# A change to a kernel

A Trainium2 kernel in Tile for eight cores. Each change is traced through the code before it is run; then its result is given, and at the end why.

## The inputs

From the reference program:

~~~python
D_MODEL = 2048
BATCH = 1
SEQ = 256
DEPTH = 1
CHUNK = 64
Q_BLOCK = 128
D_MIX = D_MODEL
A_HEADS = 8
A_DK = 64
A_DV = 2 * A_DK
A_WIDTH = A_HEADS * A_DV
B_HEADS = 4
B_WIDTH = D_MIX - A_WIDTH
B_DV = B_WIDTH // B_HEADS
B_DK = B_DV // 2
GATE_RANK = 16
GATE_TAU = 16.0
N_BUCKETS = 32
MAX_DISTANCE = 256
N_GROUPS = 4
EXPERTS_PER_GROUP = 8
N_EXPERTS = N_GROUPS * EXPERTS_PER_GROUP
TOP_K = 2
D_EXPERT = D_MODEL // 4
MOE_BLOCK = 128
EPS = 1e-6
NEG_INF = -1e30
SZ_QA = A_HEADS * 2 * A_DK
SZ_KA = A_HEADS * 2 * A_DK
SZ_VA = A_WIDTH
SZ_QB = B_HEADS * B_DK
SZ_KB = B_HEADS * B_DK
SZ_VB = B_WIDTH
SZ_RB = B_WIDTH
SZ_ZB = GATE_RANK
D_IN = SZ_QA + SZ_KA + SZ_VA + SZ_QB + SZ_KB + SZ_VB + SZ_RB + SZ_ZB
kernel_name = "hybrid_diffattn_gla_hmoe_block"
_drawn_inputs = setup_float32
def setup_float32(seed: int = 0) -> dict:
    key = jax.random.key(0)
    ks = jax.random.split(key, 26)
    f32 = jnp.float32
    nrm = lambda k, shape, s: jax.random.normal(k, shape, f32) * s
    gain = lambda k, shape: 1.0 + 0.05 * jax.random.normal(k, shape, f32)
    D, L = D_MODEL, DEPTH
    return {
        "x": nrm(ks[0], (BATCH, SEQ, D), 1.0),
        "c": nrm(ks[1], (BATCH, D), 1.0),
        "rel_bias": nrm(ks[2], (N_BUCKETS, A_HEADS), 0.5),
        "w_ada": nrm(ks[3], (L, D, 6 * D), 0.5 * D ** -0.5),
        "b_ada": nrm(ks[4], (L, 6 * D), 0.02),
        "g_pre_mix": gain(ks[5], (L, D)),
        "g_post_mix": gain(ks[6], (L, D)),
        "w_in": nrm(ks[7], (L, D, D_IN), D ** -0.5),
        "w_alpha": nrm(ks[8], (L, GATE_RANK, B_HEADS * B_DK), GATE_RANK ** -0.5),
        "b_alpha": nrm(ks[9], (L, B_HEADS * B_DK), 0.1),
        "lam_q1": nrm(ks[10], (L, A_DK), 0.1),
        "lam_k1": nrm(ks[11], (L, A_DK), 0.1),
        "lam_q2": nrm(ks[12], (L, A_DK), 0.1),
        "lam_k2": nrm(ks[13], (L, A_DK), 0.1),
        "g_sub_a": gain(ks[14], (L, A_DV)),
        "g_norm_b": gain(ks[15], (L, B_DV)),
        "w_out": nrm(ks[16], (L, D_MIX, D), D_MIX ** -0.5),
        "g_pre_ffn": gain(ks[17], (L, D)),
        "g_post_ffn": gain(ks[18], (L, D)),
        "w_router_g": nrm(ks[19], (L, D, N_GROUPS), D ** -0.5),
        "b_router_g": nrm(ks[20], (L, N_GROUPS), 0.01),
        "w_router_e": nrm(ks[21], (L, D, N_EXPERTS), D ** -0.5),
        "b_router_e": nrm(ks[22], (L, N_EXPERTS), 0.01),
        "w1": nrm(ks[23], (L, N_EXPERTS, D, D_EXPERT), D ** -0.5),
        "w3": nrm(ks[24], (L, N_EXPERTS, D, D_EXPERT), D ** -0.5),
        "w2": nrm(ks[25], (L, N_EXPERTS, D_EXPERT, D), D_EXPERT ** -0.5),
    }
def setup_float32(seed=0):
    import zlib
    import numpy as np
    out = dict(_drawn_inputs(seed))
    spreads = {}
    factors = {'lam_q1': 4.51, 'g_post_ffn': 3.868, 'b_router_g': 8.0, 'b_router_e': 3.975}
    for name, (base, spread) in spreads.items():
        noise = np.random.default_rng([zlib.crc32(name.encode()), seed]).standard_normal(out[name].shape)
        drawn = base * np.exp(spread * noise) if base else spread * noise
        out[name] = __import__('jax').numpy.asarray(drawn.astype(out[name].dtype))
    for name, factor in factors.items():
        out[name] = (out[name] * factor).astype(out[name].dtype)
    return out
def setup_inputs():
    return {k: jnp.asarray(v).astype(jnp.bfloat16) for k, v in setup_float32(0).items()}
~~~

## The kernel

This version passes the check below.

~~~python
import numpy as np
from concourse import mybir
import concourse.bass as bass
A = mybir.AluOpType
AF = mybir.ActivationFunctionType
AX = mybir.AxisListType
BF = mybir.dt.bfloat16
F16 = mybir.dt.float16
F32 = mybir.dt.float32
NP_BF = mybir.dt.np(mybir.dt.bfloat16) if hasattr(mybir.dt, "np") else None
G8 = [list(range(8))]
CAP = 64
NBIG = 8
PAD = 73
EPS = 1e-6
def input_shard_spec():
    all8 = ("core_a", "core_b", "hbm")
    quad = ("core_b", "hbm")
    return {
        "w1": (None, all8, None, None),
        "w3": (None, all8, None, None),
        "w2": (None, all8, None, None),
        "w_out": (None, all8, None),
        "rel_bias": (None, quad),
        "w_alpha": (None, None, quad),
        "b_alpha": (None, quad),
    }
def _bucket(rel):
    nb, mx = 16, 8
    n = np.abs(rel)
    nf = np.maximum(n, 1).astype(np.float32)
    large = mx + (np.log(nf / np.float32(mx)) / np.float32(np.log(256 / mx)) * np.float32(nb - mx)).astype(np.int32)
    large = np.minimum(large, nb - 1)
    return np.where(rel > 0, nb, 0) + np.where(n < mx, n, large)
def _constants():
    p = np.arange(128)
    eye = np.eye(128, dtype=np.float32)
    upper = (p[:, None] < p[None, :]).astype(np.float32)
    ones = np.ones((128, 128), np.float32)
    same = (p[:, None] // 64) == (p[None, :] // 64)
    rev = ((p[:, None] > p[None, :]) & same).astype(np.float32) / 16.0
    ind = np.stack([(p // 64 == n).astype(np.float32) / 16.0 for n in range(2)], 1)
    c16 = np.concatenate([eye, upper, ones, rev, ind, eye[::-1]], 1).astype(np.float16)
    blk = (p[:, None] // 4 == p[None, :] // 4).astype(np.float32)
    iota = np.broadcast_to(np.arange(CAP, dtype=np.float32), (128, CAP))
    c32 = np.concatenate([blk, iota], 1).astype(np.float16)
    u = np.arange(384) - 256
    oh = np.zeros((32, 384), np.float32)
    oh[_bucket(u), np.arange(384)] = -1.0
    flag = np.zeros((8, 128, 2), np.float32)
    flag[:4, :, 0] = 1.0
    flag[4:, :, 1] = 1.0
    return c16, c32, oh.astype(np.float16), flag
def kernel(tc, ins, outs):
    nc = tc.nc
    PE, V, S, Q, GP = nc.tensor, nc.vector, nc.scalar, nc.sync, nc.gpsimd
    c16n, c32n, ohn, flagn = _constants()
    c16d = nc.inline_tensor(c16n, name="c16d")
    c32d = nc.inline_tensor(c32n, name="c32d")
    ohd = nc.inline_tensor(ohn, name="ohd")
    flagd = nc.inline_tensor(flagn, name="flagd")
    biasd = nc.dram_tensor("bias_skew", [2 * 384], BF)
    S.preload_act_table_set("natural_log_exp_and_others")
    from contextlib import ExitStack
    with ExitStack() as es:
        pool = es.enter_context(tc.sbuf_pool(name="keep", bufs=1))
        big = es.enter_context(tc.sbuf_pool(name="big", bufs=NBIG))
        pp = es.enter_context(tc.psum_pool(name="pp", bufs=8))
        xhp = es.enter_context(tc.sbuf_pool(name="xhp", bufs=1))
        cur = [pool]
        early = ExitStack()
        late = ExitStack()
        epool = early.enter_context(tc.sbuf_pool(name="early", bufs=1))
        def K(name, shape, dt):
            return pool.tile(shape, dt, name=name)
        def T(name, shape, dt, tag=None, bufs=None):
            return cur[0].tile(shape, dt, name=name, tag=tag or name, bufs=bufs)
        cur[0] = epool
        def B(name, shape, dt=BF):
            return big.tile(shape, dt, name=name, tag="big")
        def P(name, shape, dt=F32):
            return pp.tile(shape, dt, name=name, tag="ps")
        xh = xhp.tile([128, 2, 4096], F16, name="xh", tag="xh")
        xs = xh[:, 1].bitcast(BF).rearrange("p (c f) -> p c f", c=2)
        c16 = K("c16", [128, 642], F16)
        rowc = T("rowc", [16, 128], BF)
        rv = lambda nm: ins[nm][0].rearrange("(r f) -> r f", f=128)
        Q.dma_start(out=rowc[:], in_=rv("c"))
        Q.dma_start(out=c16[:], in_=c16d[:])
        Q.dma_start(out=xs, in_=ins["x"][0].rearrange("(c p) f -> p c f", p=128))
        rows = T("rows", [67, 128], BF)
        rowb = T("rowb", [12, 128], BF)
        relb = T("relb", [32, 2], BF)
        GP.dma_start(out=relb[:], in_=ins["rel_bias"][:, :])
        oh = T("oh", [32, 384], F16)
        GP.dma_start(out=oh[:], in_=ohd[:])
        for i, nm in enumerate(("g_pre_mix", "g_post_mix", "g_pre_ffn", "g_post_ffn")):
            GP.dma_start(out=rows[16 * i : 16 * i + 16, :], in_=rv(nm))
        GP.dma_start(out=rows[64:65, :], in_=ins["g_sub_a"][:, :])
        GP.dma_start(out=rows[65:67, :], in_=rv("g_norm_b"))
        pid = nc.sync.partition_id()
        gpid = nc.gpsimd.partition_id()
        hist = []
        def dep(i, on):
            tc.add_manual_dep(
                i.ins, on.ins.name,
                mybir.DependencyInfo(mybir.DependencyClass.Sync, mybir.DependencyReason.DATA),
                reason="throttle",
            )
        def wdma(out, in_, small=False):
            i = Q.dma_start(out=out, in_=in_)
            back = 4 if small else 2
            if len(hist) >= back:
                dep(i, hist[-back])
            hist.append(i)
            return i
        Q.dma_start(
            out=rowb[:],
            in_=ins["b_ada"][0].rearrange("(j f) -> j f", j=6)[:, bass.ds(pid * 256, 256)].rearrange("j (b f) -> j b f", f=128),
        )
        wada = ins["w_ada"][0].rearrange("(k p) (j f) -> p k j f", p=128, j=6)
        wa1 = B("wa1", [128, 2, 16, 256])
        for j in range(2):
            Q.dma_start(out=wa1[:, j], in_=wada[:, :, j, bass.ds(pid * 256, 256)])
        c32 = K("c32", [128, 256 + CAP], F32)
        flag = K("flag", [128, 2], F32)
        GP.dma_start(out=flag[:], in_=flagd[bass.ds(gpid, 1)].rearrange("a p f -> (a p) f"))
        isb = Q.snap(pid // 4)
        r4 = nc.s_assert_within(Q.snap(pid - isb * 4), 0, 3)
        stp = nc.s_assert_within(Q.snap((256 - isb * 128) * r4), 0, 768)
        off0 = nc.s_assert_within(Q.snap(stp + isb * 3072), 0, 3456)
        off1 = nc.s_assert_within(Q.snap(stp + 128 + isb * 3456), 128, 3968)
        off2 = nc.s_assert_within(Q.snap(1024 + r4 * 256 + isb * 3072), 1024, 4864)
        off3 = nc.s_assert_within(Q.snap(2048 + r4 * 256 + isb * 3072), 2048, 5888)
        ident = c16[:, 0:128]
        upper = c16[:, 128:256]
        ones16 = c16[:, 256:384]
        revm = c16[:, 384:512]
        indm = c16[:, 512:514]
        flip = c16[:, 514:642]
        ident32 = c32[:, 0:128]
        blk4 = c32[:, 128:256]
        iota = c32[:, 256 : 256 + CAP]
        w_in = ins["w_in"][0].rearrange("(k p) f -> p k f", p=128)
        wibt = B("wib", [128, 8192])
        wib = wibt[:, 0 : 16 * 272].rearrange("p (k f) -> p k f", k=16)
        Q.dma_start(out=wib[:, :, 256:272], in_=w_in[:, :, 6144:6160])
        Q.dma_start(out=wib[:, :, 0:256], in_=w_in[:, :, bass.ds(off3, 256)])
        idb = K("idb", [128, 128], BF)
        V.tensor_copy(idb[:], ident)
        psc = P("psc", [128, 16], BF)
        PE.transpose(psc[:, :], rowc[:, :], idb[0:16, 0:16])
        cT = T("cT", [128, 16], F32)
        V.tensor_copy(cT[:], psc[:])
        cT = cT[:]
        sg = T("sg", [128, 16], F32)
        V.tensor_scalar_max(sg[:], cT, -80.0)
        S.activation(sg[:], sg[:], AF.Exp, scale=-1.0)
        V.tensor_scalar_add(sg[:], sg[:], 1.0)
        V.reciprocal(sg[:], sg[:])
        sc = T("sc", [128, 16], F16)
        V.tensor_mul(sc[:], sg[:], cT)
        psb_ = P("psb_", [128, 12], BF)
        PE.transpose(psb_[:, :], rowb[:, :], idb[0:12, 0:12])
        bada = K("bada", [128, 12], F32)
        V.tensor_copy(bada[:], psb_[:])
        bada1, bada2 = bada[:, 0:4], bada[:, 4:12]
        bvs = T("bvs", [2, 384], BF)
        bt0 = T("bt0", [128, 2, 128], BF)
        bt1 = T("bt1", [128, 2, 256], BF)
        GP.memset(bt0[64:128, :, 64:128], 1e30)
        GP.memset(bt1[64:128, :, 192:256], 1e30)
        st = T("st", [128, 2], F32)
        xn = xh[:, 0].rearrange("p (c f) -> p c f", c=2)
        S.activation(xn[:, 0, :], xs[:, 0, :], AF.Square, accum_out=st[:, 0:1])
        V.scalar_tensor_tensor(
            out=xn[:, 1, :], in0=xs[:, 1, :], scalar=1.0, in1=xs[:, 1, :], op0=A.mult, op1=A.mult, accum_out=st[:, 1:2]
        )
        def rstd(out, ss, n, name):
            V.tensor_scalar(out=out, in0=ss, scalar1=1.0 / n, scalar2=EPS, op0=A.mult, op1=A.add)
            S.activation(out, out, AF.Ln)
            S.activation(out, out, AF.Exp, scale=-0.5)
        rx = T("rx", [128, 2], F32)
        rstd(rx[:], st[:], 2048, "rx")
        for c in range(2):
            V.tensor_scalar(out=xn[:, c, :], in0=xs[:, c, :], scalar1=rx[:, c : c + 1], scalar2=None, op0=A.mult)
        pb = P("pb", [2, 384])
        PE.matmul(pb[:], lhsT=relb[:], rhs=oh[:], start=True, stop=True)
        S.copy(bvs[:], pb[:])
        S.dma_start(out=biasd[:].rearrange("(h f) -> h f", h=2), in_=bvs[:])
        pa = P("pa", [128, 4])
        for j in range(2):
            for b in range(2):
                for k in range(16):
                    PE.matmul(
                        pa[:, 2 * j + b : 2 * j + b + 1], lhsT=wa1[:, j, k, b * 128 : (b + 1) * 128],
                        rhs=sc[:, k : k + 1], start=k == 0, stop=k == 15,
                    )
        a1 = T("a1", [128, 4], F32)
        a1i = V.tensor_add(a1[:], pa[:], bada1)
        a1g = T("a1g", [128, 8, 4], F32)
        def exchange(stream, pairs, **kw):
            with tc.collective(
                replica_groups=G8, shared_outs=[sy for _, _, sy in pairs], sems=len(pairs), stream=stream
            ) as cc:
                incs = []
                for (o, i, sy), sem in zip(pairs, cc.sems):
                    incs.append(cc.remote_dma_broadcast_einops(o, i, remote_sem=sem, **kw))
                for (o, i, sy), sem, inc in zip(pairs, cc.sems, incs):
                    cc.wait_inc(sem, inc, acquire=[sy])
        exchange("s0", [(a1g[:], a1[:], a1g[:])], repeat="R p f -> S p R f")
        tick = T("tick", [1, 1], F32)
        ti = GP.tensor_copy(tick[:], a1[0:1, 0:1])
        wsrc = T("wsrc", [128, 512], F16)
        V.tensor_scalar(out=wsrc[:], in0=xn[:, 0, 0:512], scalar1=a1[:, 0:1], scalar2=None, op0=A.mult)
        psv = P("psv", [128, 67], BF)
        pvi = PE.transpose(psv[:, :], rows[:, :], idb[0:67, 0:67])
        dep(pvi, a1i)
        vec = K("vec", [128, 67], F32)
        V.tensor_copy(vec[:], psv[:])
        gpreT, gpmT, gpfT, gqfT = (vec[:, 16 * i : 16 * i + 16] for i in range(4))
        warm = P("warm", [128, 512])
        for i in range(6):
            PE.matmul(warm[:], lhsT=ident, rhs=wsrc[:], start=True, stop=True)
        amul = T("amul", [128, 8, 2], F32)
        ami = V.scalar_tensor_tensor(
            out=amul[:], in0=a1g[:, :, 2:4], scalar=1.0, in1=gpreT.rearrange("p (r b) -> p r b", b=2), op0=A.add, op1=A.mult
        )
        for b, bt, nk in ((0, bt0, 128), (1, bt1, 256)):
            for q in range(2):
                nq = nk - 64 * q
                o = 256 - 128 * b - 127 + 64 * q
                src = bass.AP(biasd[:].tensor, o, [[1, 64], [384, 2], [1, nq]])
                dep(GP.dma_start(out=bt[64 * q : 64 * q + 64, :, 0:nq], in_=src), ami)
        wia = B("wia", [128, 16, 512])
        i = wdma(wia[:, :, 256:512], w_in[:, :, bass.ds(off2, 256)])
        dep(i, ti)
        wdma(wia[:, :, 0:128], w_in[:, :, bass.ds(off0, 128)])
        wdma(wia[:, :, 128:256], w_in[:, :, bass.ds(off1, 128)])
        c32h = T("c32h", [128, 128 + CAP], F16)
        dep(GP.dma_start(out=c32h[:], in_=c32d[:]), ami)
        dep(GP.tensor_copy(c32[:, 0:128], ident), ami)
        GP.tensor_copy(c32[:, 128:], c32h[:])
        wa2 = [B(f"wa2{i}", [128, 2, 16, 256]) for i in range(2)]
        for j in range(4):
            wdma(wa2[j // 2][:, j % 2], wada[:, :, 2 + j, bass.ds(pid * 256, 256)])
        wout = xh[:, 0].bitcast(BF).rearrange("p (c f) -> p c f", c=2)
        lamr = T("lamr", [128, 4, 64], BF)
        for i, nm in enumerate(("lam_q1", "lam_k1", "lam_q2", "lam_k2")):
            dep(GP.dma_start(out=lamr[:, i, :], in_=ins[nm][0:1, :].broadcast_to([128, 64])), ami)
        wal = T("wal", [17, 128], BF)
        dep(GP.dma_start(out=wal[0:16, :], in_=ins["w_alpha"][0]), ami)
        dep(GP.dma_start(out=wal[16:17, :], in_=ins["b_alpha"][:, :]), ami)
        w13 = []
        w2c = []
        def load_w13(e):
            r = []
            for nm in ("w1", "w3"):
                t = B(f"{nm}_{e}", [128, 16, 512])
                src = ins[nm][0, e].rearrange("(k p) f -> p k f", p=128)
                for h in range(8):
                    wdma(t[:, 2 * h : 2 * h + 2, :], src[:, 2 * h : 2 * h + 2, :], True)
                r.append(t)
            w13.append(r)
        def load_w2(n):
            t = B(f"w2_{n}", [128, 4, 4, 512])
            for e in range(4):
                src = ins["w2"][0, e].rearrange("(f p) d -> p f d", p=128)
                for h in range(2):
                    wdma(t[:, e, 2 * h : 2 * h + 2], src[:, 2 * h : 2 * h + 2, n * 512 : (n + 1) * 512], True)
            w2c.append(t)
        hT = xh[:, 1].rearrange("p (k t) -> p k t", k=16)
        for k4 in range(4):
            pt = P("pt", [128, 4, 256], F16)
            for i in range(4):
                k = 4 * k4 + i
                for c in range(2):
                    PE.transpose(pt[:, i, c * 128 : (c + 1) * 128], xn[:, c, k * 128 : (k + 1) * 128], ident)
            for i in range(4):
                k = 4 * k4 + i
                am, sh = amul[:, k // 2, k % 2 : k % 2 + 1], a1g[:, k // 2, k % 2 : k % 2 + 1]
                if k % 8 not in (1, 4, 6):
                    hti = V.tensor_scalar(out=hT[:, k, :], in0=pt[:, i, :], scalar1=am, scalar2=sh, op0=A.mult, op1=A.add)
                else:
                    S.activation(hT[:, k, :], pt[:, i, :], AF.Identity, scale=am, bias=sh)
        wdma(wout, ins["w_out"][0].rearrange("(c p) f -> p c f", p=128))
        for e in range(4):
            load_w13(e)
        qkT = T("qkT", [128, 4, 256], F16)
        kvb = T("kvb", [128, 2, 384], F16)
        vA = T("vA", [128, 2, 256], F16)
        z16 = T("z16", [128, 2, 16], F16)
        zT = T("zT", [32, 256], F16)
        GP.memset(zT[:], 1.0)
        sr = T("sr", [128, 2, 256], F32)
        for c in range(2):
            ps = P("psb", [128, 272])
            for k in range(16):
                PE.matmul(ps[:], lhsT=hT[:, k, c * 128 : (c + 1) * 128], rhs=wib[:, k, :], start=k == 0, stop=k == 15)
            V.tensor_copy(z16[:, c, :], ps[:, 256:272])
            V.tensor_copy(vA[:, c, :], ps[:, 0:256])
        pzt = P("pzt", [16, 2, 128], F16)
        lastpe = [None]
        def proj(b):
            ps = P("ps", [128, 256])
            for k in range(16):
                lastpe[0] = PE.matmul(ps[:], lhsT=wia[:, k, b * 128 : (b + 1) * 128], rhs=hT[:, k, :], start=k == 0, stop=k == 15)
            if b < 2:
                V.tensor_scalar(out=qkT[:, b, :], in0=ps[:], scalar1=qs[:, 0:1], scalar2=None, op0=A.mult)
            else:
                S.copy(qkT[:, b, :], ps[:])
        qs = T("qs", [128, 1], F32)
        dep(V.tensor_scalar(out=qs[:], in0=flag[:, 0:1], scalar1=-0.125, scalar2=flag[:, 1:2], op0=A.mult, op1=A.add), hti)
        proj(2)
        for c in range(2):
            PE.transpose(pzt[:, c, :], z16[:, c, :], ident)
        zi = V.tensor_copy(zT[0:16, :], pzt[:].rearrange("p c f -> p (c f)"))
        pal = P("pal", [128, 2, 128])
        for c in range(2):
            PE.matmul(pal[:, c, :], lhsT=zT[0:17, c * 128 : (c + 1) * 128], rhs=wal[:], start=True, stop=True)
        proj(3)
        xo = K("xo", [128, 4, 128], BF)
        xsrc = ins["x"][0].rearrange("(c s j) (n t f) -> c t s j n f", c=2, s=8, n=4, t=4)
        for c in range(2):
            for t in range(4):
                i = GP.dma_start(
                    out=xo[4 * c + t :: 8, :, :],
                    in_=xsrc[c, t, bass.ds(gpid, 1)].rearrange("a j n f -> (a j) n f"),
                )
                dep(i, zi)
        na = T("na", [128, 2, 128], F32)
        S.activation(na[:], pal[:], AF.Abs)
        S.activation(na[:], na[:], AF.Exp, scale=-1.0)
        S.activation(na[:], na[:], AF.Ln, bias=1.0)
        la = T("la", [128, 2, 128], F16)
        V.scalar_tensor_tensor(out=la[:], in0=pal[:], scalar=0.0, in1=na[:], op0=A.min, op1=A.subtract)
        prv = P("prv", [128, 2, 128])
        PE.matmul(prv[:], lhsT=revm, rhs=la[:], start=True, stop=True)
        ptt = P("ptt", [128, 4])
        for c in range(2):
            PE.matmul(ptt[:, 2 * c : 2 * c + 2], lhsT=la[:, c, :], rhs=indm, start=True, stop=True)
        proj(0)
        er = T("er", [128, 2, 128], F32)
        S.activation(er[:], prv[:], AF.Exp)
        dec = T("dec", [128, 4], F32)
        S.activation(dec[:], ptt[:], AF.Exp)
        proj(1)
        lt = T("lt", [128, 2, 64], F32)
        i = GP.tensor_tensor(out=lt[:], in0=lamr[:, 0::2, :], in1=lamr[:, 1::2, :], op=A.mult)
        dep(i, zi)
        ld = T("ld", [128, 2], F32)
        V.tensor_reduce(ld[:], lt[:], AX.X, A.add)
        S.activation(ld[:], ld[:], AF.Exp)
        nlam = T("nlam", [128, 1], F32)
        GP.tensor_scalar(out=nlam[:], in0=ld[:, 1:2], scalar1=ld[:, 0:1], scalar2=-0.2, op0=A.subtract, op1=A.add)
        gsel = T("gsel", [128, 2], F32)
        ga = T("ga", [128, 1], F32)
        i = GP.tensor_scalar(out=ga[:], in0=vec[:, 64:65], scalar1=flag[:, 0:1], scalar2=0.8, op0=A.mult, op1=A.mult)
        dep(i, zi)
        GP.tensor_scalar(out=gsel[:], in0=vec[:, 65:67], scalar1=flag[:, 1:2], scalar2=ga[:, 0:1], op0=A.mult, op1=A.add)
        mx = T("mx", [128, 2, 2, 2], F32)
        sm = T("sm", [128, 2, 2, 2], F32)
        pe_ = {}
        def scores(b, m):
            bt, nk = ((bt0, 128), (bt1, 256))[b]
            ps = P("pss", [128, 2, nk])
            for j in range(2):
                PE.matmul(ps[:, j, :], lhsT=flip, rhs=bt[:, j, :], start=True, stop=False)
                lastpe[0] = PE.matmul(
                    ps[:, j, :], lhsT=qkT[64 * m : 64 * m + 64, j, b * 128 : (b + 1) * 128],
                    rhs=qkT[64 * m : 64 * m + 64, 2 + j, 0:nk], start=False, stop=True,
                )
            V.tensor_reduce(mx[:, m, b, :], ps[:], AX.X, A.min)
            pr = T(f"pr{m}{b}", [128, 2, nk], F16)
            for j in range(2):
                S.activation(
                    pr[:, j, :], ps[:, j, :], AF.Exp, scale=-1.0, bias=mx[:, m, b, j : j + 1],
                    accum_out=sm[:, m, b, j : j + 1],
                )
            pe_[m, b] = pr
        wre = T("wre", [16, 4096], BF)
        wrg = T("wrg", [16, 512], BF)
        for t, nm in ((wre, "w_router_e"), (wrg, "w_router_g")):
            dep(GP.dma_start(out=t[:], in_=ins[nm][0].rearrange("(k p) e -> k (p e)", p=128)), zi)
        pa2 = P("pa2", [128, 8])
        def ada2(j):
            for b in range(2):
                for k in range(16):
                    i = PE.matmul(
                        pa2[:, 2 * j + b : 2 * j + b + 1], lhsT=wa2[j // 2][:, j % 2, k, b * 128 : (b + 1) * 128],
                        rhs=sc[:, k : k + 1], start=k == 0, stop=k == 15,
                    )
                    if b + k == 0:
                        dep(i, lastpe[0])
        for b, m in ((1, 0), (1, 1), (0, 0), (0, 1)):
            scores(b, m)
        pkv_ = P("pkvT", [128, 2, 3, 128], F16)
        for b in (2, 3, 1):
            for c in range(2):
                PE.transpose(pkv_[:, c, b - 1, :], qkT[:, b, c * 128 : (c + 1) * 128], ident)
        kd = T("kd", [128, 2, 128], F16)
        V.tensor_copy(kvb[:, 0].rearrange("p (b f) -> p b f", b=3), pkv_[:, 0])
        V.tensor_copy(kvb[:, 1].rearrange("p (b f) -> p b f", b=3), pkv_[:, 1])
        V.tensor_mul(kd[:], kvb[:, :, 0:128], er[:])
        ada2(0)
        ada2(1)
        kv = []
        for h in range(2):
            ps = P("pkv", [128, 2, 256])
            for c in range(2):
                lastpe[0] = PE.matmul(
                    ps[:, c, :], lhsT=kd[64 * h : 64 * h + 64, c, :], rhs=kvb[64 * h : 64 * h + 64, c, 128:384],
                    start=True, stop=True,
                )
            kv.append(ps)
        ada2(2)
        stt = T("stt", [128, 4, 256], F32)
        s16 = T("s16", [128, 4, 256], F16)
        oB = []
        def state(n):
            c, h = n // 2, n % 2
            if n == 0:
                V.tensor_copy(stt[:, 0, :], kv[0][:, 0, :])
            else:
                V.scalar_tensor_tensor(
                    out=stt[:, n, :], in0=stt[:, n - 1, :], scalar=dec[:, n : n + 1], in1=kv[h][:, c, :], op0=A.mult, op1=A.add
                )
            S.activation(s16[:, n, :], stt[:, n, :], AF.Copy, scale=128.0 ** -0.5)
        for n in range(4):
            state(n)
        srf = sr[:].rearrange("p c f -> p (c f)")
        vf = vA[:].rearrange("p c f -> p (c f)")
        S.activation(srf, vf, AF.Exp, scale=-1.0)
        V.tensor_scalar_min(srf, srf, 2.0 ** 60)
        S.activation(srf, srf, AF.Ln, bias=1.0)
        S.activation(srf, srf, AF.Exp, scale=-1.0)
        GP.tensor_tensor(out=srf, in0=srf, in1=vf, op=A.mult)
        rc = T("rc", [128, 2, 2, 2], F32)
        V.reciprocal(rc[:].rearrange("p a b c -> p (a b c)"), sm[:].rearrange("p a b c -> p (a b c)"))
        V.tensor_scalar(
            out=rc[:, 1].rearrange("p b c -> p (b c)"), in0=rc[:, 1].rearrange("p b c -> p (b c)"),
            scalar1=nlam[:, 0:1], scalar2=None, op0=A.mult,
        )
        pdt = P("pdt", [128, 2, 3, 128], F16)
        for b, nk in ((1, 256), (0, 128)):
            for j in range(2):
                t = T(f"t{b}{j}", [128, nk], F16)
                V.tensor_scalar(out=t[:], in0=pe_[1, b][:, j, :], scalar1=rc[:, 1, b, j : j + 1], scalar2=None, op0=A.mult)
                pd = T(f"pd{b}{j}", [128, nk], F16)
                V.scalar_tensor_tensor(
                    out=pd[:], in0=pe_[0, b][:, j, :], scalar=rc[:, 0, b, j : j + 1], in1=t[:], op0=A.mult, op1=A.add
                )
                if b == 0 and j == 0:
                    ada2(3)
                for k in range(b + 1):
                    lastpe[0] = PE.transpose(pdt[:, j, b + k, :], pd[:, k * 128 : (k + 1) * 128], ident)
        for c in range(2):
            po = P("poB", [128, 256])
            for h in range(2):
                n = 2 * c + h
                PE.matmul(
                    po[64 * h : 64 * h + 64, :], lhsT=qkT[:, 0, n * 64 : n * 64 + 64], rhs=s16[:, n, :], start=True, stop=True
                )
            oB.append(po)
        pdT = T("pdT", [128, 2, 3, 128], F16)
        for j in range(2):
            pdi = (V.tensor_copy if j else S.copy)(pdT[:, j], pdt[:, j])
        ssq = T("ssq", [128, 2, 3], F32)
        a2 = T("a2", [128, 8], F32)
        dep(V.tensor_add(a2[:], pa2[:], bada2), pdi)
        a2g = K("a2g", [128, 8, 8], F32)
        exchange("s1", [(a2g[:], a2[:], a2g[:])], repeat="R p f -> S p R f")
        junk = T("junk", [128, 256], F16)
        for c in range(2):
            S.activation(junk[:], oB[c][:], AF.Square, accum_out=ssq[:, c, 2:3])
        oA = []
        for b in range(2):
            ps = P("poA", [128, 256])
            for j in range(2):
                for k in range(b + 1):
                    lastpe[0] = PE.matmul(
                        ps[:, j * 128 : (j + 1) * 128], lhsT=pdT[:, j, b + k, :],
                        rhs=vA[:, k, j * 128 : (j + 1) * 128], start=k == 0, stop=k == b,
                    )
            oA.append(ps)
        ptr = P("ptr", [128, 36, 16], BF)
        for e in range(36):
            w_ = wrg[:, e::4] if e < 4 else wre[:, e - 4 :: 32]
            i = PE.transpose(ptr[:, e, :], w_, idb[0:16, 0:16])
            if e == 0:
                dep(i, lastpe[0])
        rs = T("rs", [128, 2, 3], F32)
        def head_rstd(sl, n, fl_):
            t = rs[:, :, sl]
            V.tensor_scalar(out=t, in0=ssq[:, :, sl], scalar1=1.0 / n, scalar2=EPS, op0=A.mult, op1=A.add)
            S.activation(t, t, AF.Ln)
            S.activation(t, t, AF.Exp, scale=-0.5)
            V.tensor_scalar(out=t, in0=t, scalar1=flag[:, fl_ : fl_ + 1], scalar2=None, op0=A.mult)
        head_rstd(slice(2, 3), 256, 1)
        tbs = []
        for c in range(2):
            tb = T(f"tb{c}", [128, 256], F32)
            V.scalar_tensor_tensor(out=tb[:], in0=oB[c][:], scalar=rs[:, c, 2:3], in1=sr[:, c, :], op0=A.mult, op1=A.mult)
            tbs.append(tb)
        for c in range(2):
            for j in range(2):
                S.activation(junk[:, 0:128], oA[c][:, j * 128 : (j + 1) * 128], AF.Square, accum_out=ssq[:, c, j : j + 1])
        head_rstd(slice(0, 2), 128, 0)
        pmx = P("pmx", [128, 2, 2, 128], F16)
        for c in range(2):
            tb = tbs[c]
            om = T(f"om{c}", [128, 256], F16)
            for j in range(2):
                V.scalar_tensor_tensor(
                    out=om[:, j * 128 : (j + 1) * 128], in0=oA[c][:, j * 128 : (j + 1) * 128], scalar=rs[:, c, j : j + 1],
                    in1=tb[:, j * 128 : (j + 1) * 128], op0=A.mult, op1=A.add,
                )
                lastpe[0] = PE.transpose(pmx[:, j, c, :], om[:, j * 128 : (j + 1) * 128], ident)
        mixT = K("mixT", [128, 2, 256], F16)
        for j in range(2):
            mxi = V.tensor_scalar(
                out=mixT[:, j, :], in0=pmx[:, j].rearrange("p c f -> p (c f)"), scalar1=gsel[:, j : j + 1], scalar2=None, op0=A.mult
            )
        av = a2g[:].rearrange("p r (j b) -> p j r b", j=4)
        gt = T("gt", [128, 4, 16], F32)
        g16 = lambda t: t.rearrange("p (r b) -> p r b", b=2)
        gtr = gt[:].rearrange("p v (r b) -> p v r b", b=2)
        GP.tensor_tensor(out=gtr[:, 0], in0=av[:, 0], in1=g16(gpmT), op=A.mult)
        GP.tensor_copy(gtr[:, 1], av[:, 1])
        GP.tensor_scalar(out=gtr[:, 2], in0=av[:, 2], scalar1=1.0, scalar2=None, op0=A.add)
        GP.tensor_tensor(out=gtr[:, 2], in0=gtr[:, 2], in1=g16(gpfT), op=A.mult)
        GP.tensor_tensor(out=gtr[:, 3], in0=av[:, 3], in1=g16(gqfT), op=A.mult)
        hi = T("hi", [128, 4, 16], F16)
        lo = T("lo", [128, 4, 16], F16)
        GP.tensor_copy(hi[:], gt[:])
        GP.tensor_tensor(out=lo[:], in0=gt[:], in1=hi[:], op=A.subtract)
        wide = []
        for part, eng in ((hi, GP), (lo, GP)):
            w0 = 8 * len(wide)
            t = hT[:, w0 : w0 + 8, :].rearrange("p a b -> p (a b)").rearrange("p (v j t) -> p v j t", v=16, j=32)
            eng.tensor_copy(t, part[:].rearrange("p v (n t) -> p (v n) t", t=4).unsqueeze(2).to_broadcast([128, 16, 32, 4]))
            wide.append(t)
        wr = K("wr", [128, 16, 36], F32)
        brr = K("brr", [32, 36], BF)
        i = GP.dma_start(out=brr[:, 0:4], in_=ins["b_router_g"][0:1, :].broadcast_to([32, 4]))
        dep(i, zi)
        i = GP.dma_start(out=brr[:, 4:36], in_=ins["b_router_e"][0:1, :].broadcast_to([32, 32]))
        dep(i, zi)
        wri = S.copy(wr[:].rearrange("p k e -> p e k"), ptr[:])
        dep(wri, mxi)
        early.close()
        cur[0] = late.enter_context(tc.sbuf_pool(name="late", bufs=1, reuse_waits="tile"))
        yo, rsv = [], []
        for n in range(4):
            yt = T(f"yo{n}", [128, 2, 512], F16)
            for c in range(2):
                ps = P("pyo", [128, 512])
                for b in range(2):
                    PE.matmul(
                        ps[:], lhsT=mixT[:, b, c * 128 : (c + 1) * 128], rhs=wout[:, b, n * 512 : (n + 1) * 512],
                        start=b == 0, stop=b == 1,
                    )
                (V.tensor_copy if c else S.copy)(yt[:, c, :], ps[:])
            yo.append(yt)
            rsv.append(T(f"rsv{n}", [128, 8, 128], F16))
        def modulation():
            res = []
            for v, nm in enumerate(("g1", "shf", "g2", "g3")):
                ps = P("pgx", [128, 4, 128])
                for n in range(4):
                    for i, part in enumerate(wide):
                        lt_ = part[:, 4 * v + n].rearrange("p a b -> p (a b)")
                        PE.matmul(ps[:, n, :], lhsT=lt_, rhs=ident, start=i == 0, stop=i == 1)
                t = K(nm, [128, 4, 128], F32)
                (V.tensor_copy if v % 2 else S.copy)(t[:], ps[:])
                res.append(t)
            return res
        def scatter_reduce(stream, srcs, dsts):
            pairs = []
            for s_, d_ in zip(srcs, dsts):
                o = d_[:].rearrange_multi_partition("(j c t) r f -> j c t r f", j=16, c=2, t=4)
                pairs.append((o, s_[:].rearrange("p c (t f) -> p c t f", t=4), o.to_physical()))
            exchange(stream, pairs, rearrange="R (S j) c t f -> S j c t R f")
        for n in range(4):
            scatter_reduce(f"s{n % 2}", yo[n : n + 1], rsv[n : n + 1])
        g1, shf, g2, g3 = modulation()
        y1 = P("y1", [128, 4, 128])
        for n in range(4):
            for r in range(8):
                PE.matmul(y1[:, n, :], lhsT=ident, rhs=rsv[n][:, r, :], start=r == 0, stop=r == 7)
        sq5 = T("sq5", [128, 512], F16)
        def group_rstd(out, src, name):
            ss = T(name + "s", [128, 1], F32)
            S.activation(sq5[:], src, AF.Square, accum_out=ss[:])
            ps = P("pgr", [128, 1])
            PE.matmul(ps[:], lhsT=blk4, rhs=ss[:], start=True, stop=True)
            rstd(out, ps[:], 2048, name)
        fl = lambda t: t.rearrange("p n f -> p (n f)")
        r1 = T("r1", [128, 1], F32)
        group_rstd(r1[:], fl(y1[:]), "r1")
        x2 = T("x2", [128, 4, 128], F32)
        V.tensor_mul(fl(x2[:]), fl(y1[:]), fl(g1[:]))
        V.scalar_tensor_tensor(out=fl(x2[:]), in0=fl(x2[:]), scalar=r1[:, 0:1], in1=fl(xo[:]), op0=A.mult, op1=A.add)
        r2 = T("r2", [128, 1], F32)
        group_rstd(r2[:], fl(x2[:]), "r2")
        h2 = T("h2", [128, 4, 128], F32)
        V.tensor_mul(fl(h2[:]), fl(x2[:]), fl(g2[:]))
        V.scalar_tensor_tensor(out=fl(h2[:]), in0=fl(h2[:]), scalar=r2[:, 0:1], in1=fl(shf[:]), op0=A.mult, op1=A.add)
        h16, hg = [], []
        for n in range(4):
            t = T(f"h16{n}", [128, 128], F16)
            GP.tensor_copy(t[:], h2[:, n, :])
            h16.append(t)
            hg.append(T(f"hg{n}", [128, 2, 512], F16, tag=f"hg{n}"))
        def gather(stream, srcs, dsts):
            pairs = []
            for s_, d_ in zip(srcs, dsts):
                i = s_[:].rearrange_multi_partition("(j c t) f -> j c t f", j=16, c=2, t=4)
                o = d_[:].rearrange("p c (t f) -> p c t f", t=4)
                pairs.append((o, i, d_[:].rearrange("p c f -> p (c f)")))
            exchange(stream, pairs, repeat="R j c t f -> S (R j) c t f")
        ph = P("ph", [128, 4, 128])
        for n in range(4):
            PE.transpose(ph[:, n, :], h2[:, n, :], ident32)
        h2T = T("h2T", [128, 4, 128], F32)
        V.tensor_copy(h2T[:, 0:2, :], ph[:, 0:2, :])
        S.copy(h2T[:, 2:4, :], ph[:, 2:4, :])
        pl = P("pl", [32, 36])
        for n in range(4):
            for t in range(4):
                PE.matmul(
                    pl[:], lhsT=h2T[:, n, t::4], rhs=wr[:, 4 * n + t, :], start=n + t == 0, stop=n + t == 6
                )
        warm2 = P("warm", [128, 128])
        for i in range(81):
            PE.matmul(warm2[:], lhsT=ident, rhs=h16[0][:], start=True, stop=True)
        lg = T("lg", [32, 36], F32)
        V.tensor_add(lg[:], pl[:], brr[:])
        gm = T("gm", [32, 8], F32)
        V.tensor_reduce(gm[:, 0:1], lg[:, 0:4], AX.X, A.max)
        V.tensor_scalar(out=gm[:, 1:2], in0=gm[:, 0:1], scalar1=-1.0, scalar2=None, op0=A.mult)
        ge = T("ge", [32, 4], F32)
        S.activation(ge[:], lg[:, 0:4], AF.Exp, bias=gm[:, 1:2], accum_out=gm[:, 2:3])
        gs = T("gs", [32, 4], F32)
        V.tensor_scalar(out=gs[:], in0=lg[:, 0:4], scalar1=gm[:, 0:1], scalar2=None, op0=A.is_ge)
        V.tensor_scalar(out=gs[:], in0=gs[:], scalar1=1e30, scalar2=-1e30, op0=A.mult, op1=A.add)
        em = T("em", [32, 4, 8], F32)
        V.tensor_tensor(
            out=em[:], in0=lg[:, 4:36].rearrange("p (g e) -> p g e", g=4), in1=gs[:].unsqueeze(2).to_broadcast([32, 4, 8]), op=A.add
        )
        emf = em[:].rearrange("p g e -> p (g e)")
        t8 = T("t8", [32, 8], F32)
        V.max(t8[:], emf)
        V.tensor_scalar(out=gm[:, 3:4], in0=t8[:, 0:1], scalar1=-1.0, scalar2=None, op0=A.mult)
        ex = T("ex", [32, 32], F32)
        S.activation(ex[:], emf, AF.Exp, bias=gm[:, 3:4])
        S.activation(gm[:, 4:5], t8[:, 1:2], AF.Exp, bias=gm[:, 3:4])
        V.tensor_scalar(out=gm[:, 5:6], in0=gm[:, 4:5], scalar1=1.0, scalar2=gm[:, 2:3], op0=A.add, op1=A.mult)
        V.reciprocal(gm[:, 6:7], gm[:, 5:6])
        cw = T("cw", [32, 32], F32)
        V.scalar_tensor_tensor(out=cw[:], in0=emf, scalar=t8[:, 1:2], in1=ex[:], op0=A.is_ge, op1=A.mult)
        V.tensor_scalar(out=cw[:], in0=cw[:], scalar1=gm[:, 6:7], scalar2=None, op0=A.mult)
        gather("s0", h16, hg)
        cwl = T("cwl", [128, 2, 4], F32)
        ci = cw[:].rearrange_multi_partition("(j c) e -> j c e", j=16, c=2)
        exchange("s1", [(cwl[:], ci, cwl[:])], rearrange="R j c (S e) -> S (R j) c e")
        mk = T("mk", [128, 2, 4], F16)
        V.tensor_scalar(out=mk[:], in0=cwl[:], scalar1=0.0, scalar2=None, op0=A.is_gt)
        ppos = P("ppos", [128, 2, 4])
        PE.matmul(ppos[:, 0, :], lhsT=upper, rhs=mk[:, 0, :], start=True, stop=True)
        PE.matmul(ppos[:, 1, :], lhsT=ones16, rhs=mk[:, 0, :], start=True, stop=False)
        PE.matmul(ppos[:, 1, :], lhsT=upper, rhs=mk[:, 1, :], start=False, stop=True)
        pos = T("pos", [128, 2, 4], F32)
        off = T("off", [128, 2, 4], F32)
        V.tensor_scalar(out=off[:], in0=mk[:], scalar1=-1024.0, scalar2=1024.0, op0=A.mult, op1=A.add)
        V.tensor_add(pos[:], ppos[:], off[:])
        pcnt = P("pcnt", [128, 4])
        for c in range(2):
            PE.matmul(pcnt[:], lhsT=ones16, rhs=mk[:, c, :], start=c == 0, stop=c == 1)
        cnt = T("cnt", [128, 1], F32)
        V.tensor_reduce(cnt[:], pcnt[:], AX.X, A.max)
        cnti = T("cnti", [1, 1], mybir.dt.int32)
        V.tensor_copy(cnti[:], cnt[0:1, :])
        sg_ = T("sgt", [128, 2, 4, CAP], F16)
        sw = T("sw", [128, 2, 4, CAP], F16)
        for c in range(2):
            V.tensor_tensor(
                out=sg_[:, c], in0=iota.unsqueeze(1).to_broadcast([128, 4, CAP]),
                in1=pos[:, c].unsqueeze(2).to_broadcast([128, 4, CAP]), op=A.is_equal,
            )
        for c in range(2):
            for e in range(4):
                GP.tensor_scalar(
                    out=sw[:, c, e, :], in0=sg_[:, c, e, :], scalar1=cwl[:, c, e : e + 1], scalar2=None, op0=A.mult,
                )
        hTg = hT
        for k2 in range(8):
            ps = P("phg", [128, 2, 256])
            for i in range(2):
                k = 2 * k2 + i
                n, t = k // 4, k % 4
                for c in range(2):
                    PE.matmul(
                        ps[:, i, :], lhsT=hg[n][:, c, t * 128 : (t + 1) * 128],
                        rhs=sg_[:, c].rearrange("p a b -> p (a b)"), start=c == 0, stop=c == 1,
                    )
            (V.tensor_copy if k2 % 2 else S.copy)(hTg[:, 2 * k2 : 2 * k2 + 2, :], ps[:])
            if k2 == 3:
                ET = mybir.EngineType
                most = nc.values_load(cnti[0:1, 0:1], engines=[ET.PE, ET.Activation, ET.DVE, ET.Pool], min_val=0, max_val=256)
        for n in range(4):
            GP.memset(yo[n][:], 0.0)
        with tc.If(most > 64, preferred_fallthrough_block=True):
            for i in range(PAD):
                PE.matmul(warm2[:, 0:64], lhsT=ident, rhs=ident[:, 0:64], start=True, stop=True)
            cwx = T("cwx", [128, 2, 4], F32)
            V.scalar_tensor_tensor(out=cwx[:], in0=pos[:], scalar=64.0, in1=cwl[:], op0=A.is_ge, op1=A.mult)
            hTx = xh[:, 0].rearrange("p (k t) -> p k t", k=16)
            for k in range(16):
                ps = P("phx", [128, 256], F16)
                for c in range(2):
                    PE.transpose(ps[:, c * 128 : (c + 1) * 128], hg[k // 4][:, c, (k % 4) * 128 : (k % 4 + 1) * 128], ident)
                (V.tensor_copy if k % 2 else S.copy)(hTx[:, k, :], ps[:])
            hx = h2T[:].rearrange("p n f -> p (n f)").bitcast(F16).rearrange("p (f t) -> p f t", f=4)
            for e in range(4):
                for f in range(4):
                    pab = []
                    for i in range(2):
                        ps = P("pabx", [128, 256])
                        for k in range(16):
                            PE.matmul(ps[:], lhsT=w13[e][i][:, k, f * 128 : (f + 1) * 128], rhs=hTx[:, k, :], start=k == 0, stop=k == 15)
                        pab.append(ps)
                    sl = T(f"slx{e}{f}", [128, 256], F32, tag="sl", bufs=2)
                    S.activation(sl[:], pab[0][:], AF.Exp, scale=-1.0)
                    V.tensor_scalar_min(sl[:], sl[:], 2.0 ** 60)
                    S.activation(sl[:], sl[:], AF.Ln, bias=1.0)
                    S.activation(sl[:], sl[:], AF.Exp, scale=-1.0)
                    V.tensor_mul(sl[:], sl[:], pab[0][:])
                    V.tensor_mul(hx[:, f, :], sl[:], pab[1][:])
                src = ins["w2"][0, e].rearrange("(f p) d -> p f d", p=128)
                for n in range(4):
                    wx = [hg[2 * (n % 2) + h] for h in range(2)]
                    for h in range(2):
                        GP.dma_start(out=wx[h][:].bitcast(BF), in_=src[:, 2 * h : 2 * h + 2, n * 512 : (n + 1) * 512])
                    for c in range(2):
                        ps = P("pyx", [128, 512])
                        for f in range(4):
                            PE.matmul(
                                ps[:], lhsT=hx[:, f, c * 128 : (c + 1) * 128], rhs=wx[f // 2][:, f % 2, :].bitcast(BF),
                                start=f == 0, stop=f == 3,
                            )
                        V.scalar_tensor_tensor(
                            out=yo[n][:, c, :], in0=ps[:], scalar=cwx[:, c, e : e + 1], in1=yo[n][:, c, :], op0=A.mult, op1=A.add
                        )
        for n in range(4):
            load_w2(n)
        pst = P("pst", [128, 2, 2, 128], F16)
        for c in range(2):
            for pr in range(2):
                PE.transpose(pst[:, pr, c, :], sw[:, c, 2 * pr : 2 * pr + 2, :].rearrange("p a b -> p (a b)"), ident)
        swT = T("swT", [128, 2, 2, 128], F16)
        V.tensor_copy(swT[:], pst[:])
        hid = []
        for e in range(4):
            pab = []
            for i in range(2):
                ps = P("pab", [128, 4, CAP])
                for f in range(4):
                    for k in range(16):
                        PE.matmul(
                            ps[:, f, :], lhsT=w13[e][i][:, k, f * 128 : (f + 1) * 128],
                            rhs=hTg[:, k, e * CAP : (e + 1) * CAP], start=k == 0, stop=k == 15,
                        )
                pab.append(ps)
            sl = T(f"sl{e}", [128, 4, CAP], F32, tag="sl", bufs=2)
            S.activation(sl[:], pab[0][:], AF.Exp, scale=-1.0)
            V.tensor_scalar_min(sl[:], sl[:], 2.0 ** 60)
            S.activation(sl[:], sl[:], AF.Ln, bias=1.0)
            S.activation(sl[:], sl[:], AF.Exp, scale=-1.0)
            V.tensor_mul(sl[:], sl[:], pab[0][:])
            hd = T(f"hid{e}", [128, 4, CAP], F16)
            V.tensor_mul(hd[:], sl[:], pab[1][:])
            hid.append(hd)
        y2 = P("y2", [128, 4, 128])
        yg = T("yg", [128, 4, 128], F32)
        ss3 = T("ss3", [128, 4], F32)
        pg3 = P("pgr", [128, 1])
        def chain(i):
            if order[0] is not None:
                dep(i, order[0])
        order = [None]
        def owner_sum(n):
            for r in range(8):
                i = PE.matmul(y2[:, n, :], lhsT=ident, rhs=rsv[n][:, r, :], start=r == 0, stop=r == 7)
                if r == 0:
                    chain(i)
            order[0] = i
            S.activation(sq5[:, 0:128], y2[:, n, :], AF.Square, accum_out=ss3[:, n : n + 1])
            V.tensor_mul(yg[:, n, :], y2[:, n, :], g3[:, n, :])
        yc, pys = {}, {}
        def expert_out(n, pr, part=None):
            if part in (None, 0):
                yc[n, pr] = P("pyc", [128, 512])
            ps = yc[n, pr]
            fi = [(f, i) for f in range(4) for i in range(2)] if part is None else [(f, part) for f in range(4)]
            for f, i in fi:
                m = PE.matmul(
                    ps[64 * i : 64 * i + 64, :], lhsT=hid[2 * pr + i][:, f, :], rhs=w2c[n][:, 2 * pr + i, f, :],
                    start=f == 0, stop=f == 3,
                )
                if (f, i) == fi[0]:
                    chain(m)
            order[0] = m
            if part in (None, 1):
                t = T(f"yc{n}{pr}", [128, 512], F16, tag=f"yc{pr}", bufs=2)
                S.copy(t[:], ps[:])
                yc[n, pr] = t
        def combine(n, pr):
            if pr == 0:
                pys[n] = [P("pys", [128, 512]) for c in range(2)]
                if n == 3:
                    for c in range(2):
                        PE.matmul(pys[n][c][:], lhsT=ident, rhs=yo[n][:, c, :], start=True, stop=False)
            for c in range(2):
                m = PE.matmul(
                    pys[n][c][:], lhsT=swT[:, pr, c, :], rhs=yc[n, pr][:], start=n < 3 and pr == 0, stop=pr == 1
                )
                if c == 0:
                    chain(m)
            order[0] = m
            if pr == 1:
                yt = yo[n]
                if n < 3:
                    for c in range(2):
                        V.tensor_add(yt[:, c, :], pys[n][c][:], yt[:, c, :])
                else:
                    S.copy(yt[:, 0, :], pys[n][0][:])
                    V.tensor_copy(yt[:, 1, :], pys[n][1][:])
                scatter_reduce(f"s{n % 2}", yo[n : n + 1], rsv[n : n + 1])
        expert_out(0, 0)
        expert_out(0, 1)
        combine(0, 0)
        for n in range(1, 4):
            expert_out(n, 0)
            combine(n - 1, 1)
            if n < 3:
                expert_out(n, 1)
                combine(n, 0)
            else:
                combine(3, 0)
                owner_sum(0)
                expert_out(3, 1, 0)
                expert_out(3, 1, 1)
                owner_sum(1)
        combine(3, 1)
        owner_sum(2)
        owner_sum(3)
        for n in range(4):
            PE.matmul(pg3[:], lhsT=blk4, rhs=ss3[:, n : n + 1], start=n == 0, stop=n == 3)
        r3 = T("r3", [128, 1], F32)
        rstd(r3[:], pg3[:], 2048, "r3")
        fo, of = [], []
        for n in range(4):
            o = T(f"fo{n}", [128, 128], BF)
            V.scalar_tensor_tensor(out=o[:], in0=yg[:, n, :], scalar=r3[:, 0:1], in1=x2[:, n, :], op0=A.mult, op1=A.add)
            fo.append(o)
            of.append(T(f"of{n}", [128, 2, 512], BF, tag=f"hg{n}"))
        gather("s3", fo, of)
        od = outs[0][0].rearrange("(c p) f -> p c f", p=128)
        for n in range(4):
            Q.dma_start(out=od[:, :, n * 512 : (n + 1) * 512], in_=of[n][:])
        late.close()
~~~

## The check

Each version is built for the chip and then run in the instruction-level simulator with its race detector on. The run must end, and the outputs must be finite and agree with the reference within bounds. A version can fail by a data race, a semaphore race, a deadlock, NaN or inf, wrong values, a read of memory that it has not written, or a refusal by the build. The simulator fills memory that was never written with NaN and refuses most reads of bytes that still belong to an earlier tile. Tile gives a tile its slot at its first write; tiles of one tag take their slots in the order in which the code first writes them, while other ready work may be reordered; a deadlock over slots is found when the kernel is built.

## Change 1, to the kernel above

~~~diff
--- before.py
+++ after.py
@@ -1,6 +1,7 @@
 import numpy as np
 from concourse import mybir
 import concourse.bass as bass
+from concourse.libnrt import PhysicalAddress, get_dma_mask_from_physical, logical_to_physical_core_id
 A = mybir.AluOpType
 AF = mybir.ActivationFunctionType
 AX = mybir.AxisListType
@@ -59,6 +60,7 @@
     c32d = nc.inline_tensor(c32n, name="c32d")
     ohd = nc.inline_tensor(ohn, name="ohd")
     flagd = nc.inline_tensor(flagn, name="flagd")
+    obuf = nc.dram_tensor("gathered", [256, 2048], BF)
     biasd = nc.dram_tensor("bias_skew", [2 * 384], BF)
     S.preload_act_table_set("natural_log_exp_and_others")
     from contextlib import ExitStack
@@ -859,14 +861,32 @@
             PE.matmul(pg3[:], lhsT=blk4, rhs=ss3[:, n : n + 1], start=n == 0, stop=n == 3)
         r3 = T("r3", [128, 1], F32)
         rstd(r3[:], pg3[:], 2048, "r3")
-        fo, of = [], []
-        for n in range(4):
-            o = T(f"fo{n}", [128, 128], BF)
-            V.scalar_tensor_tensor(out=o[:], in0=yg[:, n, :], scalar=r3[:, 0:1], in1=x2[:, n, :], op0=A.mult, op1=A.add)
+        fo = []
+        for h in range(2):
+            o = T(f"fo{h}", [128, 2, 128], BF)
+            sl2 = slice(2 * h, 2 * h + 2)
+            V.scalar_tensor_tensor(
+                out=fl(o[:]), in0=fl(yg[:, sl2, :]), scalar=r3[:, 0:1], in1=fl(x2[:, sl2, :]), op0=A.mult, op1=A.add
+            )
             fo.append(o)
-            of.append(T(f"of{n}", [128, 2, 512], BF, tag=f"hg{n}"))
-        gather("s3", fo, of)
-        od = outs[0][0].rearrange("(c p) f -> p c f", p=128)
-        for n in range(4):
-            Q.dma_start(out=od[:, :, n * 512 : (n + 1) * 512], in_=of[n][:])
+        rows_of = obuf[:].rearrange("(c r j) (h n t f) -> r h j c t n f", c=2, r=8, h=2, n=2, t=4)
+        with tc.collective(replica_groups=G8, shared_outs=[obuf[:]], sems=1, stream="s3") as cc:
+            for arm in tc.SwitchCoreId([mybir.EngineType.Pool]):
+                me = arm.logical % 8
+                first = logical_to_physical_core_id(arm.logical - me, arm.node_id_4, trn_type="TRN2")
+                to = PhysicalAddress.from_phys(first, node_id=arm.node_id_4)
+                for h in range(2):
+                    cc.remote_dma(
+                        rows_of[me, h], fo[h][:], remote_sem=cc.sems[0], pid=to.pnc, routing_id=to.rid,
+                        dma_engine_mask=get_dma_mask_from_physical(arm.pa.phys, first),
+                    )
+                if me == 0:
+                    total = 0
+                    for r in range(8):
+                        phys = logical_to_physical_core_id(arm.logical + r, arm.node_id_4, trn_type="TRN2")
+                        total += 2 * bin(get_dma_mask_from_physical(phys, first)).count("1")
+                    cc.wait_inc(cc.sems[0], total, acquire=[obuf[:]])
+        with tc.If(pid < 1, preferred_fallthrough_block=True):
+            for c in range(2):
+                Q.dma_start(out=outs[0][0, c * 128 : (c + 1) * 128, :], in_=obuf[c * 128 : (c + 1) * 128, :])
         late.close()
~~~

### Trace

1. Hunks in order.
 - Import: `PhysicalAddress`, `get_dma_mask_from_physical`, `logical_to_physical_core_id`.
 - `obuf`: DRAM tensor "gathered", [256, 2048] bf16, 1 MiB per core.
 - `fo`: four [128, 128] bf16 tiles become two [128, 2, 128] tiles, tags `fo0` and `fo1`. Tiles `of` (tags `hg0..3`) go.
 - `gather("s3", fo, of)`, an exchange with four semaphores, becomes one collective on stream s3 with one semaphore. Pool takes a per-core arm and sends two remote DMAs. Only the `me == 0` arm waits.
 - Output: four DMAs on every core become two DMAs under `tc.If(pid < 1)`.

2. SBUF. Old `fo` was 4 × 256 B and new `fo` is 2 × 512 B per partition, the same 1024 B. Tag `hg{n}` keeps its users `hg[n]`, [128, 2, 512] F16, the same size as the removed `of`. `obuf` is in DRAM. Space closes.

3. The vector op. For h=0, `sl2` is 0:2; for h=1 it is 2:4. `fl(yg[:, sl2, :])` merges n (step 128) and f (step 1) into 256 contiguous elements, and `x2` does the same. Both operands are f32 in SBUF starting at partition 0, and `r3[:, 0:1]` starts there too, so the hang described in the Trainium skill for inputs in different quadrants has no ground. `yg` is fully written by `owner_sum(0..3)`, `x2` by its two vector operations, and `r3` by `rstd`. Values equal those of the old four operations.

4. Does the row map fit? A partition of `fo` is (j c t), p = 8j + 4c + t: `xo[4 * c + t :: 8, :, :]` is filled from token c·128 + s·16 + j with s = `gpid`, column n·512 + t·128 + f. `rows_of` splits rows as (c r j), with c=2, r=8 and j=16, and columns as (h n t f), so the column is h·1024 + n·512 + t·128 + f. Tile index 2h+n is the old n.
 Core 0, h=0, p=0 goes to row 0, columns 0..127 and 512..639. Core 3, h=1, p=13 (j=1, c=1, t=1) goes to row 128+48+1=177, columns 1152..1279 and 1664..1791. Core 7, h=1, p=127 (j=15, c=1, t=3) goes to row 255, columns 1408..1535 and 1920..2047. All are the right places.

5. Coverage and overlap. One send holds 16·2·4·2·128 = 32768 elements, and its source has 128·256 = 32768. Eight cores × two sends give 524288 = 256·2048. Different r or h means disjoint bytes, so no two senders write one element and none is left unwritten.

6. Is the shape pair legal? The destination is [16, 2, 4, 2, 128] and the source [128, 2, 128]. The source's partitions come from dim 0 alone, and there is no later step across partitions, so the Trainium skill's SBUF partition rule holds. Row-major traversal agrees: (j c t) is p, then n, f. The passing load of `rowb`, [12, 128] against [6, 2, 128], shows that a plain DMA accepts equal counts with a split outer dimension. Strides on the DRAM side are j 2048, c 262144, t 128, n 512, f 1. Nothing merges, so five dimensions remain. No printed line shows a limit for `remote_dma`, and the Trainium skill does not say; this remains a build risk. bf16 to bf16 has no cast, and the last dimension is contiguous at 256 B.

7. Semaphore count. Each arm sends two DMAs to `first`, each with the mask for (own physical, first). Core 0 forms `total` as the sum over r=0..7 of 2 × popcount of that same mask, with `arm.logical + r` ranging over the eight members, itself included. If each masked engine posts one increment, the wait equals every increment of both h sends. Could a partial set meet it? The total is the sum of all of them, so none can be missing. This is the safe form given the Trainium skill's warning about two DMAs in flight on one semaphore, where only the full count means that the data has landed. There is one wait in this collective and no collective follows it, so no later round's increments mix in.

8. Must the other seven cores wait? Nothing is addressed to them: `to` is always `first`. Their `sems[0]` stays at 0 and they have no `wait_inc`, so none hangs. Core 0 issues its own sends before its wait, and the other cores' sends do not depend on that wait. The collective's entry readiness is made by the context on every core, outside the printed lines. No cycle shows.

9. Reader ordering. Core 0's Pool waits with `acquire=[obuf[:]]`; the SP DMAs then read `obuf`. Is a raw DRAM tensor tracked? `biasd` is written by an ACT DMA and later read by GP DMAs whose manual dependency is only on `ami`, so the RAW there rests on Tile's tracking of DRAM, and `acquire` records the write here. The arm lies on Pool and the If on SP. On cores without the wait the If body is not taken. Nothing else writes `obuf` before the remote writes, so an early arrival destroys nothing.

10. The If. `pid` is `nc.sync.partition_id()`, an SP value still used in earlier slices, and the body holds only `Q.dma_start`. The earlier If shows that a condition may live on a subset of engines (`most` omits SP). `pid < 1` and `me == 0` name the same core in the group. The two DMAs copy rows 0..127 and 128..255, all 2048 columns, so core 0's output is complete.

11. Cores 1 to 7 now never write `outs[0]`. Does the check read those? Nothing printed names an output shard; `input_shard_spec` covers inputs only. If every core's copy is compared, the unwritten ones give NaN. If one replicated output is taken from the first core, all is well. This point cannot be decided from the lines; the matching guards on send target, wait and store show one consistent design for a result on the first core.

12. Lifetime. `fo` is read by the sends, and its pool closes at `late.close()`; no later tile reuses it. No crossbar transpose DMA is in the kernel, so the Trainium skill's transpose and remote-write hang has no partner.

13. Weighing. The map, coverage, count and order hold. The riskiest new access is core 0's read of `obuf`, closed by `cc.wait_inc(cc.sems[0], total, acquire=[obuf[:]])`. Open risks are unwritten outputs on cores 1 to 7 and acceptance of the five-dimension remote destination. No certain fault was found, so a pass is forecast.

Verdict before the run: it passes the check (chance of passing: 69 in 100).

### Result

The version passed the check.

## Why change 1 passed

A near version produced NaN or inf:

~~~text
concourse.bass_interp.WorkerFailure: Worker process crashed during simulation: 2 (exit code 1), 3 (exit code 1), 4 (exit code 1), 5 (exit code 1), 6 (exit code 1), 7 (exit code 1), 8 (exit code 1)
Worker 2 raised bass_rust.NonfiniteError: gathered has 262144 nan elements, 100%
(The other workers' errors are in this exception's `raised`, and on stderr.)
~~~

From that version to this one:

~~~diff
--- before.py
+++ after.py
@@ -887,5 +887,6 @@
                         total += 2 * bin(get_dma_mask_from_physical(phys, first)).count("1")
                     cc.wait_inc(cc.sems[0], total, acquire=[obuf[:]])
-        for c in range(2):
-            Q.dma_start(out=outs[0][0, c * 128 : (c + 1) * 128, :], in_=obuf[c * 128 : (c + 1) * 128, :])
+        with tc.If(pid < 1, preferred_fallthrough_block=True):
+            for c in range(2):
+                Q.dma_start(out=outs[0][0, c * 128 : (c + 1) * 128, :], in_=obuf[c * 128 : (c + 1) * 128, :])
         late.close()
~~~

The riskiest point is who reads `obuf`. Every send goes to `first`, the physical core of `arm.logical - me`, so only the first core's copy of "gathered" is ever written. The line `with tc.If(pid < 1, preferred_fallthrough_block=True):` keeps the two output DMAs on that core. The near version issued them on all eight. Its message gives workers 2 to 8 as crashed, with "gathered has 262144 nan elements, 100%". That count is 128 · 2048, the slice `obuf[c * 128 : (c + 1) * 128, :]` of one DMA, never written there. Worker 1, likely the first core, is not listed. The rule comes from the check: unwritten memory holds NaN, and a DMA that reads it fails.

On the first core the reads are ordered by `cc.wait_inc(cc.sems[0], total, acquire=[obuf[:]])`. That call holds no engine; it declares the gain, and later reads of `obuf` on that core wait for it. It stands only in the `me == 0` arm, while the reads come after the join, where the largest total over the arms counts. `total` sums both sends of all eight senders, so no partial set meets it. The row map gives each (r, h) its own bytes and covers 256 · 2048 elements. That the other cores leave `outs[0]` unwritten did not fail the check.

On a chip. No chip run of this version is shown, and a pass in the simulator leaves that open.

The trace in hindsight. The forecast was right. Step 10 decided it, with steps 5 and 7: guard, full coverage and full count. Step 8 is false where it says of the other seven cores "Their `sems[0]` stays at 0": the join pads the arms that announce less up to the largest total, so a wait after the join cannot hang on those cores. Its statement that the other cores' sends do not depend on core 0's wait is true. Step 9 is false where it says "Core 0's Pool waits": `wait_inc` executes nothing there, and the later reads of `obuf` wait for the count. The recounts hold: 32768 elements per send, 16 sends, 524288 in all. The pass settles two open doubts: the five-dimension destination of step 6 builds, and step 11's unwritten outputs on cores 1 to 7 are accepted. Step 8's entry readiness rested on lines not printed.

To carry over. When an all-core gather is narrowed to one receiving core, check that every later read of the gathered buffer is guarded to that core, and that the declared count covers all sends into it.
